# A change to a kernel

A Trainium2 kernel in raw Bass for eight cores. Each change is traced through the code before it is run; then its result is given, and at the end why.

## The inputs

From the reference program:

~~~python
D_MODEL = 1024
BATCH = 32
SEQ = 256
DEPTH = 4
DEC_BATCH = 4
DEC_SEQ = 2048
PAST_LEN = 256
GRID_W = 64
N_MIXERS = 3
D_FF = 4 * D_MODEL
D_RNN = D_MODEL
LRU_BLOCK = 256
N_LRU_BLOCKS = D_RNN // LRU_BLOCK
LRU_CONV_W = 4
LRU_C = 8.0
CONF_CONV_W = 31
NA_HEAD_DIM = 64
NA_HEADS = D_MODEL // NA_HEAD_DIM
NA_WIN_ROWS = 8
NA_WIN_COLS = 16
Q_BLOCK = 128
ATT_SCALE = NA_HEAD_DIM ** -0.5
EPS = 1e-6
N_LRU_LAYERS = (DEPTH + 2) // 3
N_CONV_LAYERS = (DEPTH + 1) // 3
N_NA_LAYERS = DEPTH // 3
F32 = jnp.float32
def setup_inputs(seed: int = 0) -> dict:
    key = jax.random.key(seed)
    ks = iter(jax.random.split(key, 48))
    def nrm(shape, s):
        return jax.random.normal(next(ks), shape, F32) * s
    d = D_MODEL
    u = jax.random.uniform(next(ks), (N_LRU_LAYERS, 2, D_RNN), F32, 0.9, 0.999)
    a_base = u ** (1.0 / LRU_C)
    lru_lambda = jnp.log(a_base) - jnp.log1p(-a_base)
    return {
        'x_prompt': nrm((BATCH, SEQ, d), 1.0),
        'x_sample': nrm((DEC_BATCH, DEC_SEQ, d), 1.0),
        'state_lru': nrm((DEC_BATCH, N_LRU_LAYERS, 2, D_RNN), 0.5),
        'cache_k': nrm((DEC_BATCH, N_NA_LAYERS, PAST_LEN, NA_HEADS, NA_HEAD_DIM), 1.0),
        'cache_v': nrm((DEC_BATCH, N_NA_LAYERS, PAST_LEN, NA_HEADS, NA_HEAD_DIM), 1.0),
        'c': nrm((DEC_BATCH, d), 1.0),
        'c_ctx': nrm((d,), 1.0),
        'w_mod': nrm((DEPTH, d, 6 * d), 0.5 * d ** -0.5),
        'b_mod': nrm((DEPTH, 6 * d), 0.02),
        'w_ff1': nrm((DEPTH, d, D_FF), d ** -0.5),
        'w_ff2': nrm((DEPTH, D_FF, d), D_FF ** -0.5),
        'lru_w_in': nrm((N_LRU_LAYERS, d, 2 * D_RNN), d ** -0.5),
        'lru_conv_w': nrm((N_LRU_LAYERS, LRU_CONV_W, D_RNN), LRU_CONV_W ** -0.5),
        'lru_conv_b': nrm((N_LRU_LAYERS, D_RNN), 0.02),
        'lru_w_a': nrm((N_LRU_LAYERS, 2, N_LRU_BLOCKS, LRU_BLOCK, LRU_BLOCK), LRU_BLOCK ** -0.5),
        'lru_b_a': nrm((N_LRU_LAYERS, 2, D_RNN), 0.02),
        'lru_w_x': nrm((N_LRU_LAYERS, 2, N_LRU_BLOCKS, LRU_BLOCK, LRU_BLOCK), LRU_BLOCK ** -0.5),
        'lru_b_x': nrm((N_LRU_LAYERS, 2, D_RNN), 0.02),
        'lru_lambda': lru_lambda,
        'lru_w_out': nrm((N_LRU_LAYERS, D_RNN, d), D_RNN ** -0.5),
        'conf_w_pw1': nrm((N_CONV_LAYERS, d, 2 * d), d ** -0.5),
        'conf_b_pw1': nrm((N_CONV_LAYERS, 2 * d), 0.02),
        'conf_dw_w': nrm((N_CONV_LAYERS, CONF_CONV_W, d), CONF_CONV_W ** -0.5),
        'conf_dw_b': nrm((N_CONV_LAYERS, d), 0.02),
        'conf_ln_g': 1.0 + nrm((N_CONV_LAYERS, d), 0.02),
        'conf_ln_b': nrm((N_CONV_LAYERS, d), 0.02),
        'conf_w_pw2': nrm((N_CONV_LAYERS, d, d), d ** -0.5),
        'conf_b_pw2': nrm((N_CONV_LAYERS, d), 0.02),
        'na_w_qkv': nrm((N_NA_LAYERS, d, 3 * d), d ** -0.5),
        'na_w_o': nrm((N_NA_LAYERS, d, d), d ** -0.5),
        'na_rpb': nrm((N_NA_LAYERS, NA_HEADS, 2 * NA_WIN_ROWS - 1, 2 * NA_WIN_COLS - 1), 0.1),
        'final_g': 1.0 + nrm((d,), 0.02),
    }
~~~

## The kernel

This version passes the check below. Parts that the changes do not touch are left out, as marked.

~~~python
import numpy as np
from contextlib import ExitStack
import concourse.bass as bass
import concourse.mybir as mybir
from concourse.bass_utils import run_bass_kernel_spmd
F32 = mybir.dt.float32
BF16 = mybir.dt.bfloat16
ALU = mybir.AluOpType
AF = mybir.ActivationFunctionType
T = 2048
D = 1024
NCH = 8
TB = 512
NTB = 4
# ... lines 15 to 19 left out
def _smalls_layout():
# ... lines 21 to 45 left out
    add('one', 8)
    return off, cur
SM_OFF, SM_N = _smalls_layout()
def _fm(v):
    v = np.asarray(v, np.float32)
    lead = v.shape[:-1]
    a = v.reshape(lead + (8, 128))
# ... lines 53 to 59 stand in the diff
        self.engine = engine
        self.held = {}
    def wait_ge(self, sem, value):
        if value > self.held.get(sem.name, 0):
            self.engine.wait_ge(sem, value)
            self.held[sem.name] = value
# ... lines 66 to 85 left out
ITEMS = att_items()
NIT = len(ITEMS)
LOOK = 4
LOC = [0]
for it_ in ITEMS:
# ... lines 91 to 97 stand in the diff
                tiles += [('lin', l // 3, n), ('lax', l // 3, n), ('lout', l // 3, n)]
        elif l % 3 == 1:
            tiles += [('pw1', 0, g) for g in range(4)]
            tiles += [('diag', 0, c) for c in range(NCH)]
            tiles += [('pw2', 0, hf) for hf in range(2)]
        else:
# ... lines 104 to 115 stand in the diff
TILE_DMAS = {'lin': 2, 'lax': 4, 'qk': 2, 'pw1': 2, 'diag': 0}
TILE_READY = []
slot_dmas = [0] * 4
for n_, t_ in enumerate(TILES):
    slot_dmas[n_ % 4] += TILE_DMAS.get(t_[0], 1)
    TILE_READY.append(16 * slot_dmas[n_ % 4])
def build_program():
    nc = bass.Bass("TRN2", target_bir_lowering=False)
    def din(name, shape):
        return nc.dram_tensor(name, list(shape), F32, kind="ExternalInput").ap()
    def dout(name, shape):
        return nc.dram_tensor(name, list(shape), F32, kind="ExternalOutput").ap()
    xin = din('xin', [D, T])
    smalls_d = din('smalls', [128, SM_N])
    w_mod = din('w_mod', [4, D, 6 * D])
# ... lines 131 to 148 left out
    with es:
        def sb(name, shape, dt):
            return es.enter_context(nc.sbuf_tensor(name, list(shape), dt))
        xT = sb('xT', [128, NCH, T], F32)
        h = sb('h', [128, NCH, T], BF16)
        wr = [sb('wr%d' % i, [128, 4096], BF16) for i in range(4)]
        sm = sb('smalls_sb', [128, SM_N], F32)
        mod = sb('mod', [128, 4, 48], F32)
        ones = sb('ones', [128, 128], BF16)
        scb = sb('scb', [128, 8], BF16)
        stt = sb('stt', [128, 256], F32)
        cch = sb('cch', [128, 2, 32], F32)
        scr = sb('scr', [128, 18752], F32)
# ... lines 162 to 168 stand in the diff
        s_sty = [sem('st_y%d' % i) for i in range(4)]
# ... lines 170 to 177 stand in the diff
        s_stt, s_ly, s_lres = sem('stt'), sem('ly'), sem('lres')
        s_pw1, s_sg, s_zp, s_dg, s_dw, s_zc = sem('pw1'), sem('sg'), sem('zp'), sem('dg'), sem('dw'), sem('zc')
        s_zst, s_cst, s_cln, s_csq = sem('zst'), sem('cst'), sem('cln'), sem('csq')
        s_t1, s_zs, s_pw2, s_ctm, s_cres = sem('t1'), sem('zs'), sem('pw2'), sem('ctm'), sem('cres')
        s_ninit, s_qkv, s_qev, s_kev, s_kt = sem('ninit'), sem('qkv'), sem('qev'), sem('kev'), sem('kt')
        s_vev, s_va, s_S, s_ts, s_exp = sem('vev'), sem('va'), sem('S'), sem('ts'), sem('exp')
        s_pv, s_on, s_tr, s_ot, s_no, s_nres = sem('pv'), sem('on'), sem('tr'), sem('ot'), sem('no'), sem('nres')
        s_out = sem('out')
        def S(name, idx=None):
            o, n = SM_OFF[name]
            if idx is None:
                return sm[:, o:o + n]
            return sm[:, o + idx:o + idx + 1]
        def scr_f32(off, n):
            return scr[:, off:off + n]
        def scr_bf16(off, n):
            return scr[:, off:off + n // 2].bitcast(BF16)
        def xs(c, tb):
            return xT[:, c, tb * TB:(tb + 1) * TB]
        m_ap = S('m', 0)
        eps_ap = S('eps', 0)
        one_ap = S('one', 0)
        def n_f1(l, g, tb, c):
            return ((l * NG + g) * NTB + tb) * G + c + 1
        def n_f2(l, g, tb, oc):
            return ((l * NG + g) * NTB + tb) * NCH + oc + 1
# ... lines 204 to 206 left out
            return run * 80 + pos + 1
        def n_qkv(c, k):
# ... lines 209 to 220 stand in the diff
                return s_lmm, n_lmm(l * 4 + k, 79)
            if kind == 'pw1':
                return s_pw1, (k + 1) * 16
            if kind == 'diag':
                return s_dw, (k + 1) * 4
            if kind == 'pw2':
                return s_pw2, (k + 1) * 16
            if kind == 'wo':
                return s_no, (k + 1) * 16
            return s_qkv, n_qkv(2 * k + 1, 11)
        def tile_ready(n):
# ... lines 232 to 243 stand in the diff
        yb = scr[:, 10288:10288 + 2048].bitcast(BF16).rearrange("p (c n) -> p c n", c=2)
        lC = scr[:, 12336:12336 + 2048]
        Hd = [scr[:, 14384:14384 + 2048], scr[:, 16432:16432 + 2048]]
        HT = T // 2
# ... lines 248 to 283 left out
        bars = {}
        for l in range(LAYERS):
            bars[l, 'norm1'] = len(bars) + 1
            if l % 3 == 1:
# ... lines 288 to 295 stand in the diff
        def lru_dst(buf, d, hs, tb):
            if d == 0:
                o_ = (tb - 2 * hs) * TB
                return buf[:, o_:o_ + TB]
            hi = T - 1 - tb * TB - hs * HT
            lo = hi - TB
            return buf[:, hi:lo:-1] if lo >= 0 else buf[:, hi::-1]
        def lru_tbs(d, hs):
            return [2 * hs, 2 * hs + 1] if d == 0 else [2 * (1 - hs) + 1, 2 * (1 - hs)]
# ... lines 305 to 325 stand in the diff
                        w.wait_ge(s_lres, (run - 1) * 32 + (pos + 72 - 48) + 1)
                elif pos < 56:
# ... lines 328 to 330 left out
                return ps[:, pos % 8, :]
            def lru(l, j):
                for n in range(4):
# ... lines 334 to 338 left out
                    for cc in range(2):
                        for tb in range(NTB):
                            bank = lru_bank(run, cc * 4 + tb)
                            for k in range(NCH):
                                mm = pe.matmul(bank, win[:, k, 256 + cc * 128:256 + (cc + 1) * 128],
# ... lines 344 to 430 left out
            def attention(l):
# ... lines 432 to 498 left out
                for hf in range(2):
                    wo = wtile(('wo', 0, hf))[:, 0:4096].rearrange("p (k n) -> p k n", k=8)
                    w.wait_ge(*tile_ready(TILE_AT['wo', 0, hf]))
                    w.wait_ge(s_ot, 8 * 16)
                    for tb in range(NTB):
                        for o4 in range(4):
# ... lines 505 to 507 left out
                            for k in range(NCH):
                                mm = pe.matmul(ps[:, i % 4, :], wo[:, k, o4 * 128:(o4 + 1) * 128],
# ... lines 510 to 549 stand in the diff
                elif l % 3 == 1:
                    conf(l)
# ... lines 552 to 583 stand in the diff
                    run = j * 4 + n
# ... lines 585 to 595 left out
                    for co in range(2):
# ... lines 597 to 602 left out
                        for d in range(2):
                            idx = (j * 2 + d) * 8 + ch
                            for hs in range(2):
                                q = ((run * 2 + co) * 2 + d) * 2 + hs
                                Ah, Bh, Ch = Aset[q % 2], Bset[q % 2], Cset[q % 2]
# ... lines 608 to 613 stand in the diff
                                        act.activation(out=lru_dst(buf, d, hs, tb), in_=ps[:, pos % 8, :], func=AF.Sigmoid,
# ... lines 615 to 626 stand in the diff
                            act.activation(out=lC[:, tb * TB:(tb + 1) * TB], in_=ps[:, pos % 8, :],
                                           func=AF.Gelu_apprx_tanh).then_inc(s_lev, 1)
                            pos += 1
# ... lines 630 to 635 stand in the diff
                        w.wait_ge(s_pw1, 2 * i + 2)
                        if i >= 2:
                            w.wait_ge(s_zp, ((i - 2) // 4) * 8 + (i - 2) % 4 + 1)
                        act.activation(out=sg[i % 2], in_=ps[:, (2 * i + 1) % 8, :], func=AF.Sigmoid,
                                       bias=sm[:, ob1 + 8 + c:ob1 + 9 + c]).then_inc(s_sg, 1)
                barrier(act, w, l, 'glu')
                for c in range(NCH):
                    for tb in range(NTB):
                        i = c * 4 + tb
                        w.wait_ge(s_dw, i + 1)
                        act.activation(out=zc(c)[:, tb * TB:(tb + 1) * TB], in_=ps[:, i % 8, :], func=AF.Identity,
                                       bias=sm[:, odb + c:odb + c + 1]).then_inc(s_zc, 1)
                barrier(act, w, l, 'dw')
                for tb in range(NTB):
                    if tb:
                        w.wait_ge(s_cst, 2 * tb)
                    for c in range(NCH):
                        act.activation(out=zcb[:, c, :], in_=zc(c)[:, tb * TB:(tb + 1) * TB],
                                       func=AF.Copy).then_inc(s_zst, 1)
# ... lines 655 to 661 stand in the diff
                                       bias=sm[:, olb + c:olb + c + 1],
# ... lines 663 to 668 stand in the diff
                        w.wait_ge(s_ninit, 6)
                        w.wait_ge(s_S, c * NIT)
                        for hh in range(2):
                            act.activation(out=QTm[64 * hh:64 * hh + 64, hh, tb * TB:(tb + 1) * TB],
                                           in_=ps[64 * hh:64 * hh + 64, tb, :], func=AF.Identity,
                                           scale=0.125).then_inc(s_qev, 1)
# ... lines 675 to 689 left out
                    for n in range(NIT):
                        i, hh, ci, nchk, kind, jk, sl, cbi = ITEMS[n]
# ... lines 692 to 694 left out
                        if kind == 'loc':
                            w.wait_ge(s_ts, c * NLOC + LOC[n + 1])
                            act.activation(out=PT[n % 6], in_=tS[n % 3], func=AF.Exp, bias=cb).then_inc(s_exp, 1)
                        else:
# ... lines 699 to 723 stand in the diff
                elif l % 3 == 1:
                    conf(l)
# ... lines 726 to 768 stand in the diff
                for n in range(4):
                    run = j * 4 + n
                    for cc in range(2):
# ... lines 772 to 778 left out
                        dve.tensor_scalar(out=recp[:, cc, 1:8, 0:1], in0=recp[:, cc, 0:7, 256:257], scalar1=m_ap,
                                          scalar2=None, op0=ALU.mult).then_inc(s_lpad, 1)
# ... lines 781 to 901 left out
            def attention(l):
# ... lines 903 to 911 left out
                for c in range(NCH):
# ... lines 913 to 924 left out
                    for n in range(NIT + LOOK):
# ... lines 926 to 932 left out
                        if n >= LOOK:
                            i, hh, ci, nchk, kind, jk, sl, cbi = ITEMS[n - LOOK]
                            if ci == nchk - 1:
# ... lines 936 to 945 left out
                                if hh == 1:
                                    w.wait_ge(s_tr, c * 16 + i + 1)
                                    dve.tensor_copy(out=oT[:, c, i * 128:(i + 1) * 128],
                                                    in_=ps[:, 7, 0:64].bitcast(BF16)).then_inc(s_ot, 1)
                for hf in range(2):
                    for tb in range(NTB):
                        for o4 in range(4):
                            oc = hf * 4 + o4
                            i = (hf * 4 + tb) * 4 + o4
                            w.wait_ge(s_no, i + 1)
                            dve.scalar_tensor_tensor(out=xs(oc, tb), in0=ps[:, i % 4, :],
                                                     scalar=mod[:, l, 16 + oc:17 + oc], in1=xs(oc, tb), op0=ALU.mult,
                                                     op1=ALU.add).then_inc(s_nres, 1)
                for i in range(2):
# ... lines 960 to 974 stand in the diff
                            v = n_f2(l, g, tb, oc)
# ... lines 976 to 986 stand in the diff
            dve.tensor_scalar(out=cch[:, 1, :], in0=cch[:, 0, :], scalar1=-16.0, scalar2=None,
# ... lines 988 to 997 stand in the diff
                elif l % 3 == 1:
                    conf(l)
# ... lines 1000 to 1010 stand in the diff
                if n >= len(TILES):
                    return
                kind, l, k = TILES[n]
                if kind == 'diag':
                    return
                slot = wr[n % 4]
                k8 = slot[:, 0:4096].rearrange("p (k n) -> p k n", k=8)
# ... lines 1018 to 1020 left out
                    w.wait_ge(*tile_done(n - 4))
# ... lines 1022 to 1030 stand in the diff
                elif kind == 'lin':
                    pool.dma_start(out=k8[:, :, 0:256], in_=rows(lru_w_in[l, :, k * 256:(k + 1) * 256])).then_inc(s, 16)
                    pool.dma_start(out=k8[:, :, 256:512],
                                   in_=rows(lru_w_in[l, :, D + k * 256:D + (k + 1) * 256])).then_inc(s, 16)
                elif kind == 'lax':
                    m4 = slot[:, 0:2048].rearrange("p (k m n) -> p k m n", k=2, m=4)
                    for d in range(2):
                        pool.dma_start(out=m4[:, :, 2 * d, :], in_=rows(lru_w_a[l, d, k])).then_inc(s, 16)
                        pool.dma_start(out=m4[:, :, 2 * d + 1, :], in_=rows(lru_w_x[l, d, k])).then_inc(s, 16)
                elif kind == 'lout':
                    pool.dma_start(out=k2, in_=rows(lru_w_out[l, k * 256:(k + 1) * 256, :])).then_inc(s, 16)
                elif kind == 'pw1':
                    pool.dma_start(out=k8[:, :, 0:256], in_=rows(conf_w_pw1[0, :, k * 256:(k + 1) * 256])).then_inc(s, 16)
                    pool.dma_start(out=k8[:, :, 256:512],
                                   in_=rows(conf_w_pw1[0, :, D + k * 256:D + (k + 1) * 256])).then_inc(s, 16)
                elif kind == 'pw2':
                    pool.dma_start(out=k8, in_=rows(conf_w_pw2[0, :, k * 512:(k + 1) * 512])).then_inc(s, 16)
                elif kind == 'qk':
                    pool.dma_start(out=k8[:, :, 0:256], in_=rows(na_w_qkv[0, :, k * 256:(k + 1) * 256])).then_inc(s, 16)
                    pool.dma_start(out=k8[:, :, 256:512],
                                   in_=rows(na_w_qkv[0, :, D + k * 256:D + (k + 1) * 256])).then_inc(s, 16)
                elif kind == 'v':
                    v8 = slot[:, 0:2048].rearrange("p (k n) -> p k n", k=8)
# ... lines 1054 to 1062 stand in the diff
            for c in range(NCH):
                if c:
# ... lines 1065 to 1081 stand in the diff
                for tb in range(NTB):
                    i = c * 4 + tb
                    w.wait_ge(s_kev, i + 1)
                    sp.dma_start(out=kv[:, c, tb * TB:(tb + 1) * TB], in_=kst[i % 2]).then_inc(s_stk[i % 2], 16)
# ... lines 1086 to 1226 left out
~~~

## The check

Each version is built for the chip and then run in the instruction-level simulator with its race detector on. The run must end, and the outputs must be finite and agree with the reference within bounds. A version can fail by a data race, a semaphore race, a deadlock, NaN or inf, wrong values, a read of memory that it has not written, or a refusal by the build. The simulator fills memory that was never written with NaN and refuses most reads of bytes that still belong to an earlier tile.

## Change 1, to the kernel above

~~~diff
--- before.py
+++ after.py
@@ -53,7 +53,7 @@
     a = np.moveaxis(a, -1, 0)
     return np.ascontiguousarray(a).reshape(128, -1)
 LAYERS = 4
-G = 4
+G = 8
 NG = DFF // (G * 128)
 class Waits:
     def __init__(self, engine):
@@ -91,7 +91,7 @@
     LOC.append(LOC[-1] + (it_[4] == 'loc'))
 NLOC = LOC[-1]
 def weight_tiles():
-    tiles = [('mod', 0, cg) for cg in range(12)]
+    tiles = []
     for l in range(LAYERS):
         if l % 3 == 0:
             for n in range(4):
@@ -104,12 +104,8 @@
             for cp in range(4):
                 tiles += [('qk', 0, cp), ('v', 0, cp)]
             tiles += [('wo', 0, hf) for hf in range(2)]
-        todo = list(range(12)) if l + 1 < LAYERS else []
         for g in range(NG):
-            tiles += [('ff1', l, g), ('ff2', l, g)]
-            for _ in range(2 if g % 2 == 0 else 1):
-                if todo:
-                    tiles.append(('mod', l + 1, todo.pop(0)))
+            tiles += [('ff1', l, 2 * g), ('ff1', l, 2 * g + 1), ('ff2', l, 2 * g), ('ff2', l, 2 * g + 1)]
     return tiles
 TILES = weight_tiles()
 TILE_AT = {t: n for n, t in enumerate(TILES)}
@@ -162,7 +158,9 @@
         ps = es.enter_context(nc.psum_tensor('ps', [128, 8, 512], F32))
         def sem(name):
             return es.enter_context(nc.semaphore(name))
-        s_ldx, s_lds, s_ctx, s_ldf, s_sts = sem('ld_x'), sem('ld_smalls'), sem('ld_ctx'), sem('ld_f'), sem('st_state')
+        s_ldx = [sem('ld_x%d' % i) for i in range(4)]
+        s_lds, s_ctx, s_ldf, s_sts = sem('ld_smalls'), sem('ld_ctx'), sem('ld_f'), sem('st_state')
+        s_m = [sem('w_mod%d' % i) for i in range(3)]
         s_w = [sem('w_slot%d' % i) for i in range(4)]
         s_stk = [sem('st_k%d' % i) for i in range(2)]
         s_stv = [sem('st_v%d' % i) for i in range(2)]
@@ -170,8 +168,8 @@
         s_bar = sem('barrier')
         s_ones, s_scb, s_cexp, s_cch = sem('ones'), sem('scb'), sem('cexp'), sem('cch')
         s_modmm, s_mod = sem('modmm'), sem('mod')
-        s_sq, s_stat, s_sqrt = sem('sq'), sem('stat'), sem('sqrt')
-        s_rec, s_tmp, s_h = sem('rec'), sem('tmp'), sem('h')
+        s_sq, s_stat, s_ln, s_rstd = sem('sq'), sem('stat'), sem('ln'), sem('rstd')
+        s_tmp, s_ha, s_hv = sem('tmp'), sem('h_act'), sem('h_dve')
         s_f1, s_relu, s_hid, s_f2, s_fres = sem('f1'), sem('relu'), sem('hid'), sem('f2'), sem('fres')
         s_lmm, s_lev, s_lpad, s_lconv = sem('lmm'), sem('lev'), sem('lpad'), sem('lconv')
         s_xfb, s_lexp, s_lbx, s_scan = sem('xfb'), sem('lexp'), sem('lbx'), sem('scan')
@@ -209,12 +207,10 @@
             return c * 12 + k + 1
         def tile_done(n):
             kind, l, k = TILES[n]
-            if kind == 'mod':
-                return s_modmm, l * 12 + k + 1
             if kind == 'ff1':
-                return s_f1, n_f1(l, k, NTB - 1, G - 1)
+                return s_f1, n_f1(l, k // 2, NTB - 1, G - 1)
             if kind == 'ff2':
-                return s_f2, n_f2(l, k, NTB - 1, NCH - 1)
+                return s_f2, n_f2(l, k // 2, NTB - 1, NCH - 1)
             if kind == 'lin' or kind == 'lax':
                 return s_lmm, n_lmm(l * 4 + k, 47)
             if kind == 'lout':
@@ -232,12 +228,12 @@
             return s_w[n % 4], TILE_READY[n]
         def wtile(t):
             return wr[TILE_AT[t] % 4]
-        sq = scr_bf16(0, 8 * 512).rearrange("p (c n) -> p c n", c=8)
-        rstd = scr_f32(2048, 512)
-        tmps = [scr_f32(2560, 512), scr_f32(3072, 512)]
-        stg = [scr_f32(4096 + 512 * i, 512) for i in range(4)]
         hid = scr_bf16(0, G * T).rearrange("p (c n) -> p c n", c=G)
-        rl = [scr_f32(4096, 512), scr_f32(4608, 512)]
+        rl = [scr_f32(8192 + 512 * i, 512) for i in range(3)]
+        rstd = [scr_f32(9728 + 512 * i, 512) for i in range(2)]
+        tmps = [scr_f32(10752 + 512 * i, 512) for i in range(3)]
+        wm = [scr_bf16(12288 + 2048 * i, 4096).rearrange("p (k n) -> p k n", k=8) for i in range(3)]
+        stg = [scr_f32(12288 + 512 * i, 512) for i in range(4)]
         recp = scr[:, 0:2 * 8 * 259].rearrange("p (c s w) -> p c s w", c=2, s=8)
         xf = scr[:, 4144:4144 + 4096].rearrange("p (c n) -> p c n", c=2)
         xfb = scr[:, 8240:8240 + 2048].bitcast(BF16).rearrange("p (c n) -> p c n", c=2)
@@ -288,8 +284,6 @@
                 bars[l, 'glu'] = len(bars) + 1
                 bars[l, 'dw'] = len(bars) + 1
             bars[l, 'mix'] = len(bars) + 1
-            bars[l, 'norm2'] = len(bars) + 1
-            bars[l, 'ffn'] = len(bars) + 1
         def barrier(e, w, l, name):
             e.drain().then_inc(s_bar, 1)
             w.wait_ge(s_bar, 3 * bars[l, name])
@@ -305,21 +299,23 @@
         def tensor_program(pe):
             w = Waits(pe)
             def mod_tile(l, cg):
-                n = TILE_AT['mod', l, cg]
-                w.wait_ge(*tile_ready(n))
-                wt = wr[n % 4][:, 0:4096].rearrange("p (k n) -> p k n", k=8)
+                n = l * 12 + cg
+                w.wait_ge(s_m[n % 3], 16 * (n // 3 + 1))
+                w.wait_ge(s_mod, 4 * l + (2 if l == 0 and cg >= 4 else 0))
                 for j in range(4):
                     col = cg * 4 + j
                     for k in range(8):
-                        mm = pe.matmul(ps[:, 7, col:col + 1], wt[:, k, j * 128:(j + 1) * 128], scb[:, k:k + 1],
+                        mm = pe.matmul(ps[:, 7, col:col + 1], wm[n % 3][:, k, j * 128:(j + 1) * 128], scb[:, k:k + 1],
                                        start=(k == 0), stop=(k == 7))
                 mm.then_inc(s_modmm, 1)
-            def stats(r):
-                for tb in range(NTB):
-                    for c in range(NCH):
-                        w.wait_ge(s_sq, (r * NTB + tb) * NCH + c + 1)
-                        mm = pe.matmul(ps[:, tb, :], ones[:], sq[:, c, :], start=(c == 0), stop=(c == NCH - 1))
-                    mm.then_inc(s_stat, 1)
+            def stats(r, tb):
+                i = r * NTB + tb
+                w.wait_ge(s_ln, i)
+                for c in range(NCH):
+                    w.wait_ge(s_sq, i * NCH + c + 1)
+                    mm = pe.matmul(ps[:, 6, :], ones[:], h[:, c, tb * TB:(tb + 1) * TB], start=(c == 0),
+                                   stop=(c == NCH - 1))
+                mm.then_inc(s_stat, 1)
             def lru_bank(run, pos):
                 if pos < 8:
                     if run % 4:
@@ -510,40 +506,51 @@
                                                oT[:, k, tb * TB:(tb + 1) * TB], start=(k == 0), stop=(k == NCH - 1))
                             mm.then_inc(s_no, 1)
             def mlp(l):
-                todo = list(range(12)) if l + 1 < LAYERS else []
+                r = 2 * l + 1
+                stats(r, 0)
+                stats(r, 1)
                 for g in range(NG):
-                    w1 = wtile(('ff1', l, g))[:, 0:4096].rearrange("p (k n) -> p k n", k=8)
-                    w2 = wtile(('ff2', l, g))[:, 0:4096].rearrange("p (k n) -> p k n", k=4)
-                    w.wait_ge(*tile_ready(TILE_AT['ff1', l, g]))
-                    for tb in range(NTB):
+                    w1 = [wtile(('ff1', l, 2 * g + i))[:, 0:4096].rearrange("p (k n) -> p k n", k=8) for i in range(2)]
+                    w2 = [wtile(('ff2', l, 2 * g + i))[:, 0:4096].rearrange("p (k n) -> p k n", k=4) for i in range(2)]
+                    for tb in range(NTB):
+                        w.wait_ge(s_ha, (r * NTB + tb + 1) * 4)
+                        w.wait_ge(s_hv, (r * NTB + tb + 1) * 4)
                         for c in range(G):
                             v = n_f1(l, g, tb, c)
+                            w.wait_ge(*tile_ready(TILE_AT['ff1', l, 2 * g + c // 4]))
                             if v > 3:
                                 w.wait_ge(s_relu, v - 3)
                             for k in range(NCH):
-                                mm = pe.matmul(ps[:, (v - 1) % 3, :], w1[:, k, c * 128:(c + 1) * 128],
+                                mm = pe.matmul(ps[:, (v - 1) % 3, :], w1[c // 4][:, k, (c % 4) * 128:(c % 4 + 1) * 128],
                                                h[:, k, tb * TB:(tb + 1) * TB], start=(k == 0), stop=(k == NCH - 1))
                             mm.then_inc(s_f1, 1)
-                    w.wait_ge(*tile_ready(TILE_AT['ff2', l, g]))
+                        if g == 0 and tb + 2 < NTB:
+                            stats(r, tb + 2)
+                        if l + 1 < LAYERS and g < 3:
+                            mod_tile(l + 1, 4 * g + tb)
                     for tb in range(NTB):
                         w.wait_ge(s_hid, n_f1(l, g, tb, G - 1))
                         for oc in range(NCH):
                             v = n_f2(l, g, tb, oc)
-                            if v > 4:
-                                w.wait_ge(s_fres, v - 4)
+                            if v > 3:
+                                w.wait_ge(s_fres, v - 3)
                             for k in range(G):
-                                mm = pe.matmul(ps[:, 3 + (v - 1) % 4, :], w2[:, k, oc * 128:(oc + 1) * 128],
+                                w.wait_ge(*tile_ready(TILE_AT['ff2', l, 2 * g + k // 4]))
+                                mm = pe.matmul(ps[:, 3 + (v - 1) % 3, :], w2[k // 4][:, k % 4, oc * 128:(oc + 1) * 128],
                                                hid[:, k, tb * TB:(tb + 1) * TB], start=(k == 0), stop=(k == G - 1))
                             mm.then_inc(s_f2, 1)
-                    for _ in range(2 if g % 2 == 0 else 1):
-                        if todo:
-                            mod_tile(l + 1, todo.pop(0))
+                            if g == NG - 1 and tb and oc == 3:
+                                stats(r + 1, tb - 1)
+                stats(r + 1, NTB - 1)
             w.wait_ge(s_scb, 1)
             w.wait_ge(s_ones, 1)
-            for cg in range(12):
+            for cg in range(4):
                 mod_tile(0, cg)
+            for tb in range(NTB):
+                stats(0, tb)
+                for cg in range(4 + 2 * tb, 6 + 2 * tb):
+                    mod_tile(0, cg)
             for l in range(LAYERS):
-                stats(2 * l)
                 barrier(pe, w, l, 'norm1')
                 if l % 3 == 0:
                     lru(l, l // 3)
@@ -552,32 +559,40 @@
                 else:
                     attention(l)
                 barrier(pe, w, l, 'mix')
-                stats(2 * l + 1)
-                barrier(pe, w, l, 'norm2')
                 mlp(l)
-                barrier(pe, w, l, 'ffn')
-            stats(2 * LAYERS)
         def scalar_program(act):
             w = Waits(act)
-            def rms(r, tb):
-                for c in range(NCH):
-                    if tb:
-                        w.wait_ge(s_stat, r * NTB + tb)
-                    act.activation(out=sq[:, c, :], in_=xs(c, tb), func=AF.Square).then_inc(s_sq, 1)
-                w.wait_ge(s_stat, r * NTB + tb + 1)
-                if tb:
-                    w.wait_ge(s_tmp, (r * NTB + tb) * NCH)
-                act.activation(out=rstd, in_=ps[:, tb, :], func=AF.Sqrt, bias=eps_ap, scale=1.0 / D).then_inc(s_sqrt, 1)
-            def norm(r, l, a):
-                w.wait_ge(s_mod, (l + 1) * 3)
-                for tb in range(NTB):
-                    rms(r, tb)
-                    for c in range(NCH):
-                        i = (r * NTB + tb) * NCH + c
-                        w.wait_ge(s_tmp, i + 1)
-                        act.activation(out=h[:, c, tb * TB:(tb + 1) * TB], in_=tmps[c % 2], func=AF.Identity,
-                                       bias=mod[:, l, a + c:a + c + 1],
-                                       scale=mod[:, l, a + 8 + c:a + 9 + c]).then_inc(s_h, 1)
+            loaded = []
+            def table(name):
+                if loaded[-1:] != [name]:
+                    act.preload_act_table_set(name)
+                    loaded.append(name)
+            def square(r, tb, c):
+                if r == 0:
+                    w.wait_ge(s_ldx[tb], 16)
+                elif r % 2 == 0:
+                    w.wait_ge(s_fres, n_f2(r // 2 - 1, NG - 1, tb, c))
+                act.activation(out=h[:, c, tb * TB:(tb + 1) * TB], in_=xs(c, tb), func=AF.Square).then_inc(s_sq, 1)
+            def root(r, tb):
+                i = r * NTB + tb
+                table('natural_log_exp_and_others')
+                w.wait_ge(s_stat, i + 1)
+                if r == 2 * LAYERS and tb >= 2:
+                    w.wait_ge(s_out, (tb - 1) * NCH)
+                elif i >= 2:
+                    w.wait_ge(s_tmp, (i - 1) * NCH)
+                act.activation(out=rstd[tb % 2], in_=ps[:, 6, :], func=AF.Ln, bias=eps_ap,
+                               scale=1.0 / D).then_inc(s_ln, 1)
+                w.wait_ge(s_ln, i + 1)
+                act.activation(out=rstd[tb % 2], in_=rstd[tb % 2], func=AF.Exp, scale=-0.5).then_inc(s_rstd, 1)
+            def shift(r, tb, c):
+                i = (r * NTB + tb) * NCH + c
+                l, a = r // 2, 24 * (r % 2)
+                w.wait_ge(s_mod, 4 * l + (2 if r == 0 else 4))
+                w.wait_ge(s_tmp, i + 1)
+                act.activation(out=h[:, c, tb * TB:(tb + 1) * TB], in_=tmps[i % 3], func=AF.Identity,
+                               bias=mod[:, l, a + c:a + c + 1],
+                               scale=mod[:, l, a + 8 + c:a + 9 + c]).then_inc(s_ha, 1)
             def lru(l, j):
                 oba, obx = SM_OFF['lru_ba'][0], SM_OFF['lru_bx'][0]
                 for n in range(4):
@@ -608,6 +623,7 @@
                                 w.wait_ge(s_lconv, (run + 1) * 8)
                                 if q >= 2:
                                     w.wait_ge(s_scan, q - 1)
+                                table('sigmoid_and_others')
                                 for buf, bo in ((Ah, oba), (Bh, obx)):
                                     for tb in lru_tbs(d, hs):
                                         w.wait_ge(s_lmm, n_lmm(run, pos))
@@ -615,12 +631,15 @@
                                                        bias=sm[:, bo + idx:bo + idx + 1]).then_inc(s_lev, 1)
                                         pos += 1
                                 w.wait_ge(s_lev, n_lev(run, pos - 1))
+                                table('exp_and_others')
                                 act.activation(out=Ch, in_=Ah, func=AF.Exp,
                                                scale=cch[:, 1, idx:idx + 1]).then_inc(s_lexp, 1)
                                 act.activation(out=Ah, in_=Ah, func=AF.Exp,
                                                scale=cch[:, 0, idx:idx + 1]).then_inc(s_lexp, 1)
                                 w.wait_ge(s_lexp, q * 3 + 2)
+                                table('sqrt_and_others')
                                 act.activation(out=Ch, in_=Ch, func=AF.Sqrt, bias=one_ap, scale=-1.0).then_inc(s_lexp, 1)
+                        table('gelu_apprx_tanh_and_others')
                         w.wait_ge(s_lbx, ((run * 2 + co) + 1) * 12)
                         for tb in range(NTB):
                             w.wait_ge(s_lmm, n_lmm(run, pos))
@@ -630,6 +649,7 @@
             def conf(l):
                 ob1, odb = SM_OFF['cf_b1'][0], SM_OFF['cf_db'][0]
                 olg, olb = SM_OFF['cf_lg'][0], SM_OFF['cf_lb'][0]
+                table('sigmoid_and_others')
                 for c in range(NCH):
                     for tb in range(NTB):
                         i = c * 4 + tb
@@ -655,7 +675,9 @@
                         act.activation(out=sqz[:, c, :], in_=zc(c)[:, tb * TB:(tb + 1) * TB],
                                        func=AF.Square).then_inc(s_zst, 1)
                     w.wait_ge(s_cln, tb * 4 + 3)
+                    table('sqrt_and_others')
                     act.activation(out=crstd, in_=crstd, func=AF.Sqrt, bias=eps_ap).then_inc(s_csq, 1)
+                    table('silu_and_others')
                     for c in range(NCH):
                         w.wait_ge(s_t1, (tb * 8 + c) * 2 + 2)
                         act.activation(out=zs(c)[:, tb * TB:(tb + 1) * TB], in_=ct1[c % 2], func=AF.Silu,
@@ -663,6 +685,7 @@
                                        scale=sm[:, olg + c:olg + c + 1]).then_inc(s_zs, 1)
             def attention(l):
                 ocb = SM_OFF['colb'][0]
+                table('exp_and_others')
                 for c in range(NCH):
                     for tb in range(NTB):
                         w.wait_ge(s_qkv, n_qkv(c, tb))
@@ -699,25 +722,58 @@
                             w.wait_ge(s_S, c * NIT + n + 1)
                             act.activation(out=PT[n % 6], in_=ps[:, n % 5, 0:128], func=AF.Exp, bias=cb).then_inc(s_exp, 1)
             def mlp(l):
+                r = 2 * l + 1
+                for c in range(NCH):
+                    square(r, 0, c)
+                root(r, 0)
+                for c in range(NCH):
+                    square(r, 1, c)
+                    if c % 2 == 0:
+                        shift(r, 0, c)
+                root(r, 1)
                 for g in range(NG):
                     for tb in range(NTB):
                         for c in range(G):
                             v = n_f1(l, g, tb, c)
+                            if g == 0 and tb + 1 < NTB and c % 2 == 0:
+                                shift(r, tb + 1, c)
                             w.wait_ge(s_f1, v)
-                            if v > 2:
-                                w.wait_ge(s_hid, v - 2)
-                            act.activation(out=rl[(v - 1) % 2], in_=ps[:, (v - 1) % 3, :],
+                            if v > 3:
+                                w.wait_ge(s_hid, v - 3)
+                            act.activation(out=rl[(v - 1) % 3], in_=ps[:, (v - 1) % 3, :],
                                            func=AF.Relu).then_inc(s_relu, 1)
+                            if g == 0 and tb + 2 < NTB:
+                                square(r, tb + 2, c)
+                        if g == 0 and tb + 2 < NTB:
+                            root(r, tb + 2)
+                r = 2 * l + 2
+                for tb in range(NTB):
+                    for c in range(NCH):
+                        square(r, tb, c)
+                        if tb and c == 3:
+                            root(r, tb - 1)
+                        if tb and c >= 4 and l + 1 < LAYERS:
+                            shift(r, tb - 1, 2 * (c - 4))
+                root(r, NTB - 1)
+                if l + 1 < LAYERS:
+                    for c in range(0, NCH, 2):
+                        shift(r, NTB - 1, c)
             o, n = SM_OFF['lru_lam']
             w.wait_ge(s_lds, 16)
+            table('silu_and_others')
             act.activation(out=scb[:], in_=S('cond'), func=AF.Silu).then_inc(s_scb, 1)
+            table('natural_log_exp_and_others')
             act.activation(out=cch[:, 0, :], in_=sm[:, o:o + n], func=AF.Exp, scale=-1.0).then_inc(s_cexp, 1)
             w.wait_ge(s_cexp, 1)
             act.activation(out=cch[:, 0, :], in_=cch[:, 0, :], func=AF.Ln, bias=one_ap).then_inc(s_cexp, 1)
-            w.wait_ge(s_ldx, 16 * NCH)
             w.wait_ge(s_cch, 2)
+            for tb in range(NTB):
+                for c in range(NCH):
+                    square(0, tb, c)
+                root(0, tb)
+                for c in range(0, NCH, 2):
+                    shift(0, tb, c)
             for l in range(LAYERS):
-                norm(2 * l, l, 0)
                 barrier(act, w, l, 'norm1')
                 if l % 3 == 0:
                     lru(l, l // 3)
@@ -726,43 +782,42 @@
                 else:
                     attention(l)
                 barrier(act, w, l, 'mix')
-                norm(2 * l + 1, l, 24)
-                barrier(act, w, l, 'norm2')
                 mlp(l)
-                barrier(act, w, l, 'ffn')
-            r = 2 * LAYERS
-            for tb in range(NTB):
-                rms(r, tb)
-                for c in range(NCH):
-                    i = tb * NCH + c
-                    w.wait_ge(s_tmp, r * NTB * NCH + i + 1)
-                    if i >= 4:
-                        w.wait_ge(s_sty[i % 4], 16 * (i // 4))
-                    act.activation(out=stg[i % 4], in_=tmps[c % 2], func=AF.Identity,
-                                   scale=S('fin_g', c)).then_inc(s_out, 1)
         def vector_program(dve):
             w = Waits(dve)
-            def mod_finish(l):
-                o = SM_OFF['bmod'][0]
-                w.wait_ge(s_modmm, (l + 1) * 12)
-                dve.tensor_tensor(out=mod[:, l, :], in0=ps[:, 7, 0:48], in1=sm[:, o + l * 48:o + (l + 1) * 48],
+            def mod_finish(l, lo, hi, scale):
+                o = SM_OFF['bmod'][0] + l * 48
+                dve.tensor_tensor(out=mod[:, l, lo:hi], in0=ps[:, 7, lo:hi], in1=sm[:, o + lo:o + hi],
                                   op=ALU.add).then_inc(s_mod, 1)
-                w.wait_ge(s_mod, l * 3 + 1)
-                for a in (8, 32):
+                w.wait_ge(s_mod, 4 * l + (1 if lo == 0 else 3))
+                for a in scale:
                     dve.tensor_scalar(out=mod[:, l, a:a + 8], in0=mod[:, l, a:a + 8], scalar1=1.0, scalar2=None,
                                       op0=ALU.add).then_inc(s_mod, 1)
-            def norm(r):
-                for tb in range(NTB):
-                    w.wait_ge(s_sqrt, r * NTB + tb + 1)
-                    dve.reciprocal(out=rstd, in_=rstd).then_inc(s_rec, 1)
-                    for c in range(NCH):
-                        i = (r * NTB + tb) * NCH + c
-                        w.wait_ge(s_rec, r * NTB + tb + 1)
-                        if r < 2 * LAYERS:
-                            w.wait_ge(s_h, i - 1) if i >= 2 else None
-                        elif i - r * NTB * NCH >= 2:
-                            w.wait_ge(s_out, i - r * NTB * NCH - 1)
-                        dve.tensor_tensor(out=tmps[c % 2], in0=xs(c, tb), in1=rstd, op=ALU.mult).then_inc(s_tmp, 1)
+            def times_root(r, tb, c):
+                i = (r * NTB + tb) * NCH + c
+                w.wait_ge(s_rstd, r * NTB + tb + 1)
+                if i >= 3:
+                    n = i - 3
+                    if n % 2 == 0:
+                        w.wait_ge(s_ha, n // 2 + 1)
+                    else:
+                        w.wait_ge(s_hv, n // 2 + 1)
+                dve.tensor_tensor(out=tmps[i % 3], in0=xs(c, tb), in1=rstd[tb % 2], op=ALU.mult).then_inc(s_tmp, 1)
+                if c % 2:
+                    l, a = r // 2, 24 * (r % 2)
+                    w.wait_ge(s_mod, 4 * l + (2 if r == 0 else 4))
+                    w.wait_ge(s_tmp, i + 1)
+                    dve.tensor_scalar(out=h[:, c, tb * TB:(tb + 1) * TB], in0=tmps[i % 3],
+                                      scalar1=mod[:, l, a + 8 + c:a + 9 + c], scalar2=mod[:, l, a + c:a + c + 1],
+                                      op0=ALU.mult, op1=ALU.add).then_inc(s_hv, 1)
+            def final(tb, c):
+                n = tb * NCH + c
+                w.wait_ge(s_rstd, 2 * LAYERS * NTB + tb + 1)
+                if n >= 4:
+                    w.wait_ge(s_sty[n % 4], 16 * (n // 4))
+                o = SM_OFF['fin_g'][0]
+                dve.scalar_tensor_tensor(out=stg[n % 4], in0=xs(c, tb), scalar=sm[:, o + c:o + c + 1],
+                                         in1=rstd[tb % 2], op0=ALU.mult, op1=ALU.mult).then_inc(s_out, 1)
             def lru(l, j):
                 ocw, ocb = SM_OFF['lru_cw'][0], SM_OFF['lru_cb'][0]
                 oh0 = SM_OFF['h0'][0]
@@ -960,15 +1015,22 @@
                     w.wait_ge(s_stk[i], 16 * 16)
                     w.wait_ge(s_stv[i], 64 * 16)
             def mlp(l):
+                r = 2 * l + 1
+                for c in range(NCH):
+                    times_root(r, 0, c)
                 for g in range(NG):
+                    if g == NG - 1 and l + 1 < LAYERS:
+                        w.wait_ge(s_modmm, (l + 2) * 12)
+                        mod_finish(l + 1, 0, 16, (8,))
+                        mod_finish(l + 1, 16, 48, (32,))
                     for tb in range(NTB):
                         for c in range(G):
                             v = n_f1(l, g, tb, c)
+                            if g == 0 and tb + 1 < NTB:
+                                times_root(r, tb + 1, c)
                             w.wait_ge(s_relu, v)
-                            if g:
-                                w.wait_ge(s_f2, n_f2(l, g - 1, tb, NCH - 1))
-                            r = rl[(v - 1) % 2]
-                            dve.tensor_tensor(out=hid[:, c, tb * TB:(tb + 1) * TB], in0=r, in1=r,
+                            q = rl[(v - 1) % 3]
+                            dve.tensor_tensor(out=hid[:, c, tb * TB:(tb + 1) * TB], in0=q, in1=q,
                                               op=ALU.mult).then_inc(s_hid, 1)
                     for tb in range(NTB):
                         for oc in range(NCH):
@@ -976,11 +1038,20 @@
                             w.wait_ge(s_f2, v)
                             if g:
                                 w.wait_ge(s_fres, v - 32)
-                            dve.scalar_tensor_tensor(out=xs(oc, tb), in0=ps[:, 3 + (v - 1) % 4, :],
+                            dve.scalar_tensor_tensor(out=xs(oc, tb), in0=ps[:, 3 + (v - 1) % 3, :],
                                                      scalar=mod[:, l, 40 + oc:41 + oc], in1=xs(oc, tb), op0=ALU.mult,
                                                      op1=ALU.add).then_inc(s_fres, 1)
-                if l + 1 < LAYERS:
-                    mod_finish(l + 1)
+                            if g == NG - 1 and tb and oc >= 4:
+                                for c in (2 * (oc - 4), 2 * (oc - 4) + 1):
+                                    if l + 1 < LAYERS:
+                                        times_root(r + 1, tb - 1, c)
+                                    else:
+                                        final(tb - 1, c)
+                for c in range(NCH):
+                    if l + 1 < LAYERS:
+                        times_root(r + 1, NTB - 1, c)
+                    else:
+                        final(NTB - 1, c)
             dve.memset(ones[:], 1.0).then_inc(s_ones, 1)
             w.wait_ge(s_lds, 16)
             w.wait_ge(s_cexp, 2)
@@ -988,10 +1059,14 @@
                               op0=ALU.mult).then_inc(s_cch, 1)
             dve.tensor_scalar(out=cch[:, 0, :], in0=cch[:, 0, :], scalar1=-8.0, scalar2=None,
                               op0=ALU.mult).then_inc(s_cch, 1)
-            mod_finish(0)
-            w.wait_ge(s_ldx, 16 * NCH)
+            w.wait_ge(s_modmm, 4)
+            mod_finish(0, 0, 16, (8,))
+            for tb in range(NTB):
+                for c in range(NCH):
+                    times_root(0, tb, c)
+            w.wait_ge(s_modmm, 12)
+            mod_finish(0, 16, 48, (32,))
             for l in range(LAYERS):
-                norm(2 * l)
                 barrier(dve, w, l, 'norm1')
                 if l % 3 == 0:
                     lru(l, l // 3)
@@ -1000,11 +1075,7 @@
                 else:
                     attention(l)
                 barrier(dve, w, l, 'mix')
-                norm(2 * l + 1)
-                barrier(dve, w, l, 'norm2')
                 mlp(l)
-                barrier(dve, w, l, 'ffn')
-            norm(2 * LAYERS)
         def gpsimd_program(pool):
             w = Waits(pool)
             def load_tile(n):
@@ -1022,9 +1093,7 @@
                 s = s_w[n % 4]
                 def rows(ap):
                     return ap.rearrange("(k p) n -> p k n", p=128)
-                if kind == 'mod':
-                    pool.dma_start(out=k8, in_=rows(w_mod[l, :, k * 512:(k + 1) * 512])).then_inc(s, 16)
-                elif kind == 'ff1':
+                if kind == 'ff1':
                     pool.dma_start(out=k8, in_=rows(w_ff1[l, :, k * 512:(k + 1) * 512])).then_inc(s, 16)
                 elif kind == 'ff2':
                     pool.dma_start(out=k4, in_=rows(w_ff2[l, k * 512:(k + 1) * 512, :])).then_inc(s, 16)
@@ -1054,9 +1123,38 @@
                     pool.dma_start(out=v8, in_=rows(na_w_qkv[0, :, 2 * D + k * 256:2 * D + (k + 1) * 256])).then_inc(s, 16)
                 elif kind == 'wo':
                     pool.dma_start(out=k8, in_=rows(na_w_o[0, :, k * 512:(k + 1) * 512])).then_inc(s, 16)
+            def load_mod(l, cg):
+                n = l * 12 + cg
+                if n >= 3:
+                    w.wait_ge(s_modmm, n - 2)
+                pool.dma_start(out=wm[n % 3], in_=w_mod[l, :, cg * 512:(cg + 1) * 512].rearrange(
+                    "(k p) n -> p k n", p=128)).then_inc(s_m[n % 3], 16)
+            def load_mixer(l):
+                for n in range(TILE_AT['ff1', l, 0]):
+                    if l == 0 or n > TILE_AT['ff2', l - 1, 2 * NG - 1]:
+                        load_tile(n)
+            def load_mlp(l):
+                n = TILE_AT['ff1', l, 0]
+                for g in range(NG):
+                    load_tile(n + 4 * g)
+                    load_tile(n + 4 * g + 1)
+                    if l + 1 < LAYERS and g < 3:
+                        if g == 0:
+                            w.wait_ge(s_bar, 3 * bars[l, 'mix'])
+                        for i in range(3):
+                            load_mod(l + 1, 4 * g + i)
+                    load_tile(n + 4 * g + 2)
+                    load_tile(n + 4 * g + 3)
+                    if l + 1 < LAYERS and g < 3:
+                        load_mod(l + 1, 4 * g + 3)
+            for cg in range(12):
+                load_mod(0, cg)
+            for l in range(2):
+                load_mixer(l)
+                load_mlp(l)
             na0 = TILE_AT['qk', 0, 0]
-            for n in range(na0 + 4):
-                load_tile(n)
+            for n in range(4):
+                load_tile(na0 + n)
             w.wait_ge(s_bar, 3 * bars[2, 'norm1'])
             pool.dma_start(out=ctxK, in_=ctxk_d.rearrange("(c p) n -> p c n", p=128)).then_inc(s_ctx, 16)
             pool.dma_start(out=ctxVtmp, in_=ctxv_d.rearrange("(t p) f -> p t f", p=128)).then_inc(s_ctx, 16)
@@ -1065,17 +1163,21 @@
                     w.wait_ge(s_ts, c * NLOC)
                 pool.dma_start(out=scr[:, 12304:13456].bitcast(BF16).rearrange("p (a n) -> p a n", a=2),
                                in_=fbias[c].rearrange("p (a n) -> p a n", a=2)).then_inc(s_ldf, 16)
-                if c % 2:
+                if c in (1, 3):
                     load_tile(na0 + 4 + c - 1)
                     load_tile(na0 + 4 + c)
-            for n in range(na0 + 12, len(TILES)):
-                load_tile(n)
+                if c == 5:
+                    load_tile(na0 + 8)
+                    load_tile(na0 + 9)
+            load_mlp(2)
+            load_mixer(3)
+            load_mlp(3)
         def sync_program(sp):
             w = Waits(sp)
             xv = xin.rearrange("(c p) t -> p c t", p=128)
-            for c in range(NCH):
-                sp.dma_start(out=xT[:, c, :], in_=xv[:, c, :]).then_inc(s_ldx, 16)
             sp.dma_start(out=sm[:], in_=smalls_d[:, :]).then_inc(s_lds, 16)
+            for tb in range(NTB):
+                sp.dma_start(out=xT[:, :, tb * TB:(tb + 1) * TB], in_=xv[:, :, tb * TB:(tb + 1) * TB]).then_inc(s_ldx[tb], 16)
             kv = k_out.rearrange("(c p) t -> p c t", p=128)
             vv = v_out.rearrange("(t p) f -> p t f", p=128)
             for c in range(NCH):
~~~

### Trace

1. Diff, in order.
- `G = 8`: NG = 4096/1024 = 4.
- `weight_tiles`: mod tiles leave the `wr` ring. Each g gives ff1, ff1, ff2, ff2.
- Semaphores: `s_ldx` x4, `s_m` x3, `s_ln`, `s_rstd`, `s_ha`, `s_hv`.
- `tile_done` uses k // 2.
- `scr` is relaid: hid 0..8192, rl 8192..9728, rstd 9728..10752, tmps 10752..12288, wm 12288..18432, stg 12288..14336.
- Barriers norm2 and ffn go.
- PE: stats in bank 6, ff1 in banks 0-2, ff2 in banks 3-5, mod in bank 7 from `wm`.
- ACT: squares go into `h`, Ln/Exp replaces Sqrt and reciprocal, and table preloads appear.
- DVE: split `mod_finish`, `times_root`, `final`.
- Pool: new load order. SP: x is loaded per tb.

2. Space. hid is 8*2048 bf16 = 8192 words. wm is 3 x 2048 words and ends at 18432, below 18752. stg aliases wm[0] but is written only in layer 3's `final`, after DVE's `s_modmm` 48 wait in layer 2. Closed.

3. Initial modulation. Pool issues cg 0..2, then cg 3 waits `s_modmm` 1. PE cg 0..3 need `s_m` 16,16,16,32. DVE waits `s_modmm` 4, adds columns 0..16, and `s_mod` reaches 2. PE's cg 4 waits `s_mod` 2, so bank 7 is not written while DVE reads it. `start` clears only written bits, per the Trainium skill's PSUM page; earlier columns keep their data. The second finish waits `s_modmm` 12 and ends at `s_mod` 4. DVE reaches the norm1 barrier only after that, so the mixer cannot overwrite a live `wm`.

4. First norm. ACT `square(0, tb, c)` waits `s_ldx[tb]` 16. PE `stats(0, tb)` waits `s_ln` tb and `s_sq` 8tb+c+1. Ln waits `s_stat`, and Exp waits the Ln's own increment. Does overwriting `h` with normalized values race the stats matmul? `shift` waits `s_tmp`, which follows `s_rstd`, `s_ln` and `s_stat`; DVE's odd columns wait `s_rstd` directly. Ordered. DVE's read of `xT` is ordered with the load through the same chain.

5. tmps ring. i%3 with i counted globally; reuse waits for consumer n = i-3: even n is `s_ha` n//2+1, odd n is `s_hv` n//2+1. Since 8 divides each block, the parity of n is that of c. For i=8 (tb 1, c 0), n=5 needs `s_hv` 3, its third odd consumer. Right. rstd slot: root i waits `s_tmp` (i-1)*8, all readers of i-2. For r=8, tb 0 asks 248 and tb 1 asks 256 of the 256 increments in total; tb 2 and 3 use `s_out` 8 and 16. Right.

6. Removed waits. The hid write lost its wait on `s_f2` of g-1. DVE's preceding residual loop waits every `s_f2` value of g-1 before g starts, so the WAR is covered. rl has three slots and waits `s_hid` v-3; ff1 banks wait `s_relu` v-3; ff2 banks wait `s_fres` v-3. All match a depth of three.

7. Does the mlp g=0 interleave deadlock? ACT does squares tb 0, root 0, squares tb 1 with shifts of tb 0, root 1. PE runs stats 0 and 1, then tb 0's ff1 with `s_ha`, `s_hv` at (4r+1)*4. At tb 0, c 0: DVE does `times_root(r,1,0)`, ACT `shift(r,1,0)`, relu, `square(r,2,0)`. PE then runs `stats(r,2)`, needing those squares, which of the f1 counts need only tb 0's. ACT's root 2 follows. DVE's c=5 needs shift 2, done at ACT's c=2. tb 1 repeats for block 3, and tb 2 only shifts. No cycle.

8. Mod prefetch. Layer l+1, cg 0: n=12 asks slot 0 for 16*5 = 80, its fifth load. Pool first waits bar `mix`, so the mixer's scr is free. cg 3 loads after ff2's tiles and waits `s_modmm` 13, which PE gives at tb 0. At g=1, `load_tile(n+4)` waits ff1 of g=0, and cg 4..6 wait 14, 15, 16, all given in g=0. cg 7 waits 17, from g=1 tb 0. g=2 is alike. DVE's wait for (l+2)*12 at g=3 follows all twelve.

9. Last g. `square(2l+2, tb, c)` overwrites `h`: it waits `s_fres` of g=3, later than every ff1 matmul, and the Trainium skill's TensorE page states that matmuls complete in program order. PE runs stats tb-1 after oc 3. ACT runs root tb-1 after square c=3, which needs fres oc 3 only. DVE handles blocks 2(oc-4), +1 after fres oc≥4. At oc=5, c=3 needs shift 0, run by ACT at c=4 on fres oc 4; at oc=7, c=7 needs shift 4, run at c=6 on fres oc 6. No cycle. The tail for tb 3 is sequential.

10. Residual. At g=0 DVE overwrites xs after all `times_root` of that norm, whose reads of xs are covered by DVE's own wait for `s_tmp` i + 1 at tb 3, c = 7; ACT's squares precede those through `s_rstd`. Later g waits v-32, which is 4*8. Correct. `final` reads xs behind the `s_rstd` chain and stg waits `s_sty`. The SP side that waits on `s_out` is left out; the order tb, c is unchanged.

11. Tile ring. Layer 0: 12 mixer tiles, then ff 12..27, pw1 28..31, diag 32..39, pw2 40, 41, ff1 from 42. Pool skips diag, and pw2 waits diag 4's `s_dw` 20. Layer 2 has 10 tiles: four ahead, then c=1 loads 4, 5 after qkv of c=1, c=3 loads 6, 7, c=5 loads 8, 9. ff1 then waits tile 6. Each slot loads in TILES order, so TILE_READY holds. DVE's diag-building lines are left out.

12. Without norm2/ffn barriers, is a mixer entered early? The norm1 barrier remains, after all mlp work and next-norm writes on three engines. bars renumber consecutively. Bank 6's last Ln precedes that barrier on ACT.

13. Table sets. `preload_act_table_set` precedes each change of function; Square, Identity, Relu and Copy run under whichever is loaded. The ScalarE page calls cheap functions filler in every set; it does not say every name used here is valid, and the back end places loads anyway. Ln then Exp(-0.5x) gives rsqrt of mean plus eps, positive input.

14. Weighing: no printed line leaves an access unordered or a wait unmet. The riskiest new access is `square` into `h` while ff1 reads `h`, closed by `w.wait_ge(s_fres, n_f2(r // 2 - 1, NG - 1, tb, c))`. Remaining doubt lies in the left-out lines and the preload call. The forecast is a pass.

Verdict before the run: it passes the check (chance of passing: 83 in 100).

### Result

The version passed the check. It also gave the right result on a Trainium2 chip.

## Why change 1 passed

A near version deadlocked:

~~~text
DeadlockException: Deadlock detected!
simulate(): machine quiescent with 5 timeline(s) still parked — deadlock:
  Core 0: DVE waits for an instruction of its own.
  Core 0: DVE is stuck at I-35594 (EventSemaphore, just before kernel.py:808): mod (Sem129) is 4 and must be >= 5. DVE I-36139 (TensorTensor, kernel.py:788) would add 1, but comes 545 instructions after this wait, on the same engine; 11 more instructions would add to it.
[cut]
~~~

From that version to this one:

~~~diff
--- before.py
+++ after.py
@@ -302,5 +302,5 @@
                 n = l * 12 + cg
                 w.wait_ge(s_m[n % 3], 16 * (n // 3 + 1))
-                w.wait_ge(s_mod, 5 * l + (2 if l == 0 and cg >= 4 else 0))
+                w.wait_ge(s_mod, 4 * l + (2 if l == 0 and cg >= 4 else 0))
                 for j in range(4):
                     col = cg * 4 + j
@@ -578,5 +578,7 @@
                 table('natural_log_exp_and_others')
                 w.wait_ge(s_stat, i + 1)
-                if i >= 2:
+                if r == 2 * LAYERS and tb >= 2:
+                    w.wait_ge(s_out, (tb - 1) * NCH)
+                elif i >= 2:
                     w.wait_ge(s_tmp, (i - 1) * NCH)
                 act.activation(out=rstd[tb % 2], in_=ps[:, 6, :], func=AF.Ln, bias=eps_ap,
@@ -587,5 +589,5 @@
                 i = (r * NTB + tb) * NCH + c
                 l, a = r // 2, 24 * (r % 2)
-                w.wait_ge(s_mod, 5 * l + (2 if r == 0 else 5))
+                w.wait_ge(s_mod, 4 * l + (2 if r == 0 else 4))
                 w.wait_ge(s_tmp, i + 1)
                 act.activation(out=h[:, c, tb * TB:(tb + 1) * TB], in_=tmps[i % 3], func=AF.Identity,
@@ -788,5 +790,5 @@
                 dve.tensor_tensor(out=mod[:, l, lo:hi], in0=ps[:, 7, lo:hi], in1=sm[:, o + lo:o + hi],
                                   op=ALU.add).then_inc(s_mod, 1)
-                w.wait_ge(s_mod, 5 * l + (1 if lo == 0 else 3))
+                w.wait_ge(s_mod, 4 * l + (1 if lo == 0 else 3))
                 for a in scale:
                     dve.tensor_scalar(out=mod[:, l, a:a + 8], in0=mod[:, l, a:a + 8], scalar1=1.0, scalar2=None,
@@ -804,5 +806,5 @@
                 if c % 2:
                     l, a = r // 2, 24 * (r % 2)
-                    w.wait_ge(s_mod, 5 * l + (2 if r == 0 else 5))
+                    w.wait_ge(s_mod, 4 * l + (2 if r == 0 else 4))
                     w.wait_ge(s_tmp, i + 1)
                     dve.tensor_scalar(out=h[:, c, tb * TB:(tb + 1) * TB], in0=tmps[i % 3],
~~~

The most fragile place is the count in `s_mod`. `mod_finish` now runs twice per layer. The call with `(8,)` adds one for the `tensor_tensor` and one for the `tensor_scalar`, and the call with `(32,)` does the same: 2 + 2 = 4 per layer. So layer 0 ends at 4, and every wait must use that stride.

The near version used 5. For r = 1 its `times_root` asked `5 * l + ... 5` = 5 with `s_mod` at 4. The next increment is the `TensorTensor` of `mod_finish` for layer 1, on the same DVE queue 545 instructions later (I-36139 − I-35594). DVE runs in order, so it waits for itself, as the message states. The rule comes from the code's counts and the message. This version asks `4 * l + (2 if r == 0 else 4)`, which is 4 for r = 1, and `mod_tile`, `shift` and `mod_finish` use the same stride.

The other changed line guards the final norm. `s_tmp` stops at 8 × 4 × 8 = 256, because `final` never adds to it. The old `(i - 1) * NCH` would ask 264 at i = 34. The present line waits `s_out` at 8 and 16 instead. That second hang was not run: the first came earlier.

The trace in hindsight. The forecast was right. Steps 3 and 5 decided it: step 3 counts `s_mod` to 2 and then 4, and step 5 shows that `s_tmp` ends at 256 and that tb 2 and 3 use `s_out` 8 and 16. The trace did not test the `s_mod` waits of `shift` and `times_root` for r = 1 and later, where the near version hung. Step 10 (SP waits on `s_out`) and step 11 (diagonal building) leaned on left-out lines, and step 13 on unknown behaviour of the preload call. The simulator run and the chip run settle those doubts for this version.

To carry over. When one producer routine is split into parts called separately, recount its increments per layer and test every wait on that semaphore against the new total. Where a loop's last round swaps its producer, check that the old semaphore still reaches the value asked.
